# A change to a kernel

A Trainium2 kernel in Tile for eight cores. Each change is traced through the code before it is run; then its result is given, and at the end why.

## The inputs

From the reference program:

~~~python
D_MODEL = 1024
BATCH = 1
SEQ = 256
DEPTH = 1
CHUNK = 64
MIX_W = D_MODEL
POOL_W = MIX_W // 2
CONV_W = MIX_W - POOL_W
POOL_WINDOWS = (2, 4, 8, 16)
N_POOL_GROUPS = len(POOL_WINDOWS)
POOL_GROUP_W = POOL_W // N_POOL_GROUPS
N_CONV_GROUPS = 4
CONV_K = 3
IN_PROJ_W = POOL_W + 3 * CONV_W
MEM_LEN = 256
N_XHEADS = 4
XHEAD_DIM = D_MODEL // N_XHEADS
N_EXPERTS = 32
TOP_K = 4
D_FF = D_MODEL
SWIGLU_LIMIT = 7.0
SWIGLU_ALPHA = 1.702
EXPERT_BLOCK = 256
RMS_EPS = 1e-5
kernel_name = "hybrid_pool_conv_xattn_moe_encoder"
_drawn_inputs = setup_float32
def setup_float32(seed: int = 0) -> dict:
    key = jax.random.key(0)
    ks = jax.random.split(key, 24)
    f32 = jnp.float32
    nrm = lambda k, shape, scale: jax.random.normal(k, shape, f32) * scale
    gain = lambda k, shape: 1.0 + 0.05 * jax.random.normal(k, shape, f32)
    L = DEPTH
    return {
        "x": jax.random.normal(ks[0], (BATCH, SEQ, D_MODEL), f32),
        "mem": jax.random.normal(ks[1], (BATCH, MEM_LEN, D_MODEL), f32),
        "g_mix": gain(ks[2], (L, D_MODEL)),
        "w_in": nrm(ks[3], (L, D_MODEL, IN_PROJ_W), D_MODEL ** -0.5),
        "w_pool": nrm(ks[4], (L, N_POOL_GROUPS, POOL_GROUP_W, POOL_GROUP_W), POOL_GROUP_W ** -0.5),
        "pool_scale": 1.0 + 0.1 * jax.random.normal(ks[5], (L, POOL_W), f32),
        "conv_w": nrm(ks[6], (L, CONV_K, CONV_W), CONV_K ** -0.5),
        "w_out": nrm(ks[7], (L, MIX_W, D_MODEL), MIX_W ** -0.5),
        "g_xattn": gain(ks[8], (L, D_MODEL)),
        "g_mem": gain(ks[9], (L, D_MODEL)),
        "w_q": nrm(ks[10], (L, D_MODEL, D_MODEL), D_MODEL ** -0.5),
        "w_k": nrm(ks[11], (L, D_MODEL, D_MODEL), D_MODEL ** -0.5),
        "w_v": nrm(ks[12], (L, D_MODEL, D_MODEL), D_MODEL ** -0.5),
        "w_o": nrm(ks[13], (L, D_MODEL, D_MODEL), D_MODEL ** -0.5),
        "g_moe": gain(ks[14], (L, D_MODEL)),
        "w_router": nrm(ks[15], (L, D_MODEL, N_EXPERTS), D_MODEL ** -0.5),
        "b_router": nrm(ks[16], (L, N_EXPERTS), 0.01),
        "w_gate_up": nrm(ks[17], (L, N_EXPERTS, D_MODEL, 2 * D_FF), D_MODEL ** -0.5),
        "b_gate_up": nrm(ks[18], (L, N_EXPERTS, 2 * D_FF), 0.01),
        "w_down": nrm(ks[19], (L, N_EXPERTS, D_FF, D_MODEL), D_FF ** -0.5),
        "b_down": nrm(ks[20], (L, N_EXPERTS, D_MODEL), 0.01),
        "g_final": gain(ks[21], (D_MODEL,)),
    }
def setup_float32(seed=0):
    import zlib
    import numpy as np
    out = dict(_drawn_inputs(seed))
    spreads = {}
    factors = {'g_xattn': 3.219,
     'g_mem': 4.112,
     'b_gate_up': 35.745,
     'b_down': 40.721,
     'g_moe': 2.812,
     'b_router': 7.214}
    for name, (base, spread) in spreads.items():
        noise = np.random.default_rng([zlib.crc32(name.encode()), seed]).standard_normal(out[name].shape)
        drawn = base * np.exp(spread * noise) if base else spread * noise
        out[name] = __import__('jax').numpy.asarray(drawn.astype(out[name].dtype))
    for name, factor in factors.items():
        out[name] = (out[name] * factor).astype(out[name].dtype)
    return out
def setup_inputs():
    return {k: jnp.asarray(v).astype(jnp.bfloat16) for k, v in setup_float32(0).items()}
~~~

## The kernel

This version passes the check below. Parts that the changes do not touch are left out, as marked.

~~~python
import concourse.bass as bass
import concourse.tile as tile
from concourse import mybir
BF = mybir.dt.bfloat16
F16 = mybir.dt.float16
F32 = mybir.dt.float32
I32 = mybir.dt.int32
# ... lines 8 to 13 stand in the diff
RING = 28
A8 = ("core_a", "core_b", "hbm")
A4 = ("core_a", "core_b")
def input_shard_spec():
    return {
        "w_pool": (None, A4, "hbm", None),
        "pool_scale": (None, A4),
        "conv_w": (None, None, A8),
        "w_q": (None, None, A4),
        "w_k": (None, None, A4),
        "w_v": (None, None, A4),
        "w_o": (None, A4, None),
        "w_gate_up": (None, A8, None, None),
        "b_gate_up": (None, A8, None),
        "w_down": (None, A8, None, None),
    }
def kernel(tc, ins, outs):
    nc = tc.nc
    out = outs[0]
    PE, DVE, ACT, POOL, SP = nc.tensor, nc.vector, nc.scalar, nc.gpsimd, nc.sync
    pid_sp = SP.partition_id()
    pid_v = DVE.partition_id()
    groups = [list(range(8))]
    def bc(ap, dim, n):
        a = ap.unsqueeze(dim)
        shape = list(a.shape)
        shape[dim] = n
        return a.broadcast_to(shape)
    with (
        tc.sbuf_pool(name="keep", bufs=1) as kp,
# ... lines 44 to 49 stand in the diff
        def res(shape=(128, 512), dt=F32, name="res"):
            return ps.tile(list(shape), dt, name=name, tag="res", bufs=2)
        def misc(shape=(128, 512), dt=F32, name="misc"):
            return ps.tile(list(shape), dt, name=name, tag="misc", bufs=2)
        def gu(shape=(128, 512), dt=F32, name="gu"):
# ... lines 55 to 80 stand in the diff
            SP.dma_start(out=wi[:, :, s * 64:(s + 1) * 64], in_=w_in_v[:, :, bass.ds(pid_sp * 64 + s * 512, 64)])
# ... lines 82 to 89 stand in the diff
        SP.dma_start(out=woc[0:64, :], in_=ins["w_out"][0, bass.ds(pid_sp * 64 + 512, 64), :])
        mem = slot()[:].rearrange("p (a d) -> p a d", a=2)
        SP.dma_start(out=mem, in_=ins["mem"][0].rearrange("(a p) d -> p a d", p=128))
        wkk = slot()[:].rearrange("p (k n) -> p k n", k=8)
        SP.dma_start(out=wkk, in_=ins["w_k"][0].rearrange("(k p) n -> p k n", p=128))
        wvv = slot()[:].rearrange("p (k n) -> p k n", k=8)
        SP.dma_start(out=wvv, in_=ins["w_v"][0].rearrange("(k p) n -> p k n", p=128))
        wqq = slot()[:].rearrange("p (k n) -> p k n", k=8)
        SP.dma_start(out=wqq, in_=ins["w_q"][0].rearrange("(k p) n -> p k n", p=128))
        woo = slot()[:].rearrange("p (k n) -> p k n", k=2)
        SP.dma_start(out=woo, in_=ins["w_o"][0].rearrange("(k p) n -> p k n", p=128))
        gxa = kp.tile([128, 1024], BF, name="gxa")
        POOL.dma_start(out=gxa[:], in_=bc(ins["g_xattn"][0, :], 0, 128))
        wr = kp.tile([128, 8, 32], BF, name="wr")
        POOL.dma_start(out=wr[:], in_=ins["w_router"][0].rearrange("(k p) n -> p k n", p=128))
# ... lines 105 to 118 stand in the diff
        rb_ = kp.tile([128, 4096], BF, name="recvb")
        ab_ = kp.tile([128, 2112], BF, name="gathb")
        part1 = pb_[:].rearrange("p (a d) -> p a d", a=2)
        recv1 = rb_[:].rearrange("p (a d) -> p a d", a=2)
        hn2a = ab_[:, 0:2048]
        part3 = pb_[:, 0:1024].bitcast(F16)
        recv3 = rb_[:, 0:1024].bitcast(F16)
        part5 = pb_[:, 0:2048].rearrange("p (a d) -> p a d", a=2)
        recv5 = rb_[:, 0:2048].rearrange("p (a d) -> p a d", a=2)
        hn3a = ab_[:, 0:2112].rearrange("p (a d) -> p a d", a=2)
        fin = ab_[:, 0:2048].rearrange("p (a d) -> p a d", a=2)
# ... lines 130 to 139 stand in the diff
                jk = wk.tile([128, 1024], BF, name="jk")
                ACT.activation(jk[:], src[:, tt, :], ACTF.Square, accum_out=ss[:, tt:tt + 1])
            ms = wk.tile([128, 2], F32, name=name + "_ms")
            POOL.tensor_scalar(ms[:], ss[:], 1.0 / 1024, EPS, ALU.mult, ALU.add)
# ... lines 144 to 192 stand in the diff
        for tt in range(2):
# ... lines 194 to 206 stand in the diff
        d2 = wk.tile([128, 256], BF, name="d2")
        ACT.copy(d2[0:64, :], pd[:])
# ... lines 209 to 230 stand in the diff
                pb = (big, gu)[tt](name="pb")
# ... lines 232 to 242 stand in the diff
            if i < 8:
                src = ins["w_gate_up"][0, e, i * 128:(i + 1) * 128, :]
                d = SP.dma_start(out=t[:], in_=src)
            else:
                src = ins["w_down"][0, e, (i - 8) * 256:(i - 7) * 256, :].rearrange("(a p) d -> p a d", p=128)
                d = SP.dma_start(out=t[:].rearrange("p (a d) -> p a d", a=2), in_=src)
            if len(hist) >= DEPTH:
                tc.add_manual_dep(d.ins, hist[-DEPTH].ins.name,
                                  mybir.DependencyInfo(mybir.DependencyClass.Sync, mybir.DependencyReason.DATA),
                                  reason="load depth")
            hist.append(d)
            return t
        A2A = "R (S t) a d -> S (R t) a d"
        AG = "R (a t) d -> S (R t) a d"
        with tc.collective(replica_groups=groups, sems=6, shared_outs=[rb_[:], ab_[:]]) as cc:
            s1, s2, s3, s4, s5, s6 = cc.sems
            def a2a(dst, src, sem, pat=A2A, buf=None):
                n = cc.remote_dma_broadcast_einops(dst, src, remote_sem=sem, rearrange=pat, sizes={"t": 16})
                cc.wait_inc(sem, n, acquire=[(rb_ if buf is None else buf)[:]])
            def ag(dst, src, sem):
# ... lines 263 to 314 stand in the diff
                    jk = wk.tile([128, 512], BF, name="jkq", tag="kb", bufs=10)
                    ACT.activation(jk[0:n, :], pr[h][0:n, :], ACTF.Square, accum_out=ss[0:n, h:h + 1])
                ms = wk.tile([128, 1], F32, name=name + "_ms")
                DVE.tensor_scalar(ms[0:n, :], ss[0:n, 0:1], ss[0:n, 1:2], 1024 * EPS, ALU.add, ALU.add)
# ... lines 319 to 329 stand in the diff
                    c = hl * 1024 + h * 512
                    PE.matmul(pr[h][:], sel[:, tt, :], recv1[:, tt, c:c + 512], start=False, stop=i == 3,
                              skip_group_check=True)
            r1 = rows_square(pr, 128, "h1")
            gx32 = gxa
            for h in range(2):
                hs = slice(h * 512, (h + 1) * 512)
                hg = wk.tile([128, 512], F32, name="hg", bufs=2)
                DVE.scalar_tensor_tensor(hg[:], pr[h][:], r1[:, 0:1], gx32[:, hs], ALU.mult, ALU.mult)
# ... lines 339 to 345 stand in the diff
            for h in range(4):
                pt = big((128, 2, 2, 128), BF, name="ptq")
                for k2 in range(2):
                    kt = h * 2 + k2
                    for hl in range(2):
                        PE.transpose(pt[:, k2, hl, :], hn2a[:, hl * 1024 + kt * 128:hl * 1024 + (kt + 1) * 128], ident[:])
                if h % 2 == 0:
                    DVE.tensor_copy(hT[:, 2 * h:2 * h + 2, :, :], pt[:])
                else:
                    ACT.copy(hT[:, 2 * h:2 * h + 2, :, :], pt[:])
            for i in range(16):
                kt, hl = i // 2, i % 2
                for dt_ in range(2):
                    PE.matmul(pqs[dt_][:], wqq[:, kt, dt_ * 128:(dt_ + 1) * 128], hT[:, kt, hl, :], start=i == 0, stop=i == 15)
            for dt_ in range(2):
                ACT.activation(qT[:, dt_, 0, :], pqs[dt_][:], ACTF.Copy, scale=0.0625)
                DVE.scalar_tensor_tensor(qT[:, dt_, 1, :], pqs[dt_][:], 0.0625, qT[:, dt_, 0, :], ALU.mult, ALU.subtract)
            psc = big((128, 256), name="psc")
            terms = [(dt_, a, b) for a, b in ((0, 0), (0, 1), (1, 0)) for dt_ in range(2)]
            for i, (dt_, a, b) in enumerate(terms):
                PE.matmul(psc[:], qT[:, dt_, a, :], kT[:, dt_, b, :], start=i == 0, stop=i == 5)
            nm = wk.tile([128, 1], F32, name="nm")
            sm = wk.tile([128, 1], F32, name="sm")
            rs = wk.tile([128, 1], F32, name="rs")
            DVE.tensor_reduce(nm[:], psc[:], AX.X, ALU.max, negate=True)
            pe_ = wk.tile([128, 256], F16, name="pe")
            ACT.activation(pe_[:], psc[:], ACTF.Exp, bias=nm[:, 0:1], accum_out=sm[:, 0:1])
            ppt = misc((128, 2, 128), F16, name="ppt")
            for mt in range(2):
                PE.transpose(ppt[:, mt, :], pe_[:, mt * 128:(mt + 1) * 128], identh[:])
            pT = kp.tile([128, 2, 128], F16, name="pT")
            DVE.tensor_copy(pT[:], ppt[:])
            DVE.reciprocal(rs[:], sm[:])
            po = misc((128, 2, 128), name="po")
            for dt_ in range(2):
                for mt in range(2):
                    PE.matmul(po[:, dt_, :], vv[:, mt, dt_ * 128:(dt_ + 1) * 128], pT[:, mt, :], start=mt == 0, stop=mt == 1)
            oT = wk.tile([128, 2, 128], F16, name="oT")
            DVE.tensor_copy(oT[:, 0, :], po[:, 0, :])
            ACT.copy(oT[:, 1, :], po[:, 1, :])
            for h in range(2):
                pb = (big, gu)[h](name="pb3")
                for kt in range(2):
                    PE.matmul(pb[:], oT[:, kt, :], woo[:, kt, h * 512:(h + 1) * 512], start=kt == 0, stop=kt == 1)
                o = part3[:, h * 512:(h + 1) * 512]
                if h == 0:
                    DVE.tensor_scalar(o, pb[:], rs[:, 0:1], None, ALU.mult)
# ... lines 393 to 410 stand in the diff
            hq = wk.tile([32, 1024], F32, name="hq")
            h2 = wk.tile([32, 1024], F32, name="h2")
            r2s = wk.tile([32, 1], F32, name="r2s")
            DVE.tensor_scalar(r2s[:], r2[0:32, :], 32.0, None, ALU.mult)
            DVE.tensor_scalar(hq[:, 0:512], pr[0][0:32, :], r2s[:, 0:1], None, ALU.mult)
            ACT.activation(hq[:, 512:1024], pr[1][0:32, :], ACTF.Copy, scale=r2s[:, 0:1])
            p3 = misc((128, 8, 32), name="p3")
            for kt in range(8):
                PE.transpose(p3[:, kt, :], hq[:, kt * 128:(kt + 1) * 128], identf[0:32, 0:32])
            h3T = kT[:].rearrange("p a b c -> p (a b c)")[:, 0:512].bitcast(F32).rearrange("p (k t) -> p k t", k=8)
            DVE.tensor_copy(h3T, p3[:])
            pl = misc((32, 32), name="pl")
            for kt in range(8):
                PE.matmul(pl[:], h3T[:, kt, :], wrf[:, kt, :], start=kt == 0, stop=False)
            PE.matmul(pl[:], onef[0:1, 0:32], brf[:], start=False, stop=True)
            ACT.copy(hn3s[:, 0:1024], hq[:])
            for h in range(2):
                DVE.tensor_copy(h2[:, h * 512:(h + 1) * 512], pr[h][0:32, :])
            lg = wk.tile([32, 32], F32, name="lg")
            DVE.tensor_copy(lg[:], pl[:])
            m8 = wk.tile([32, 8], F32, name="m8")
            DVE.max(m8[:], lg[:])
            nm0 = wk.tile([32, 1], F32, name="nm0")
            DVE.tensor_scalar(nm0[:], m8[:, 0:1], -1.0, None, ALU.mult)
            ex = wk.tile([32, 32], F32, name="ex")
            ACT.activation(ex[:], lg[:], ACTF.Exp, bias=nm0[:, 0:1])
            em = wk.tile([32, 32], F32, name="em")
            es = wk.tile([32, 1], F32, name="es")
            DVE.scalar_tensor_tensor(em[:], lg[:], m8[:, 3:4], ex[:], ALU.is_ge, ALU.mult, accum_out=es[:])
            er = wk.tile([32, 1], F32, name="er")
            DVE.reciprocal(er[:], es[:])
            DVE.tensor_scalar(hn3s[:, 1024:1056], em[:], er[:, 0:1], None, ALU.mult)
            ag(hn3a, hn3s, s4)
            pgt = misc((32, 32), BF, name="pgt")
            PE.transpose(pgt[:], hn3s[:, 1024:1056], ident[0:32, 0:32])
            gt = wk.tile([32, 32], BF, name="gt")
            DVE.tensor_copy(gt[:], pgt[:])
            myg = wk.tile([128, 2, 4], F32, name="myg")
            DVE.tensor_copy(myg[:], hn3a[:, :, bass.ds(pid_v * 4 + 1024, 4)])
            msk = wk.tile([128, 2, 4], BF, name="msk")
            DVE.tensor_scalar(msk[:], myg[:], 0.0, None, ALU.is_gt)
            ppos = misc((128, 2, 4), name="ppos")
            PE.matmul(ppos[:, 0, :], tri[:], msk[:, 0, :], start=True, stop=True)
            PE.matmul(ppos[:, 1, :], ones[:], msk[:, 0, :], start=True, stop=False)
            PE.matmul(ppos[:, 1, :], tri[:], msk[:, 1, :], start=False, stop=True)
            pos = wk.tile([128, 2, 4], F32, name="pos")
            DVE.tensor_scalar(pos[:], msk[:], -1024.0, 1024.0, ALU.mult, ALU.add)
            DVE.tensor_tensor(pos[:], pos[:], ppos[:], ALU.add)
            P = wk.tile([128, 2, 4, CAP], BF, name="P", tag="kb", bufs=10)
            for tt in range(2):
                DVE.tensor_tensor(P[:, tt, :, :], bc(rowi[:, 0:CAP], 1, 4),
                                  bc(pos[:, tt, :], 2, CAP), ALU.is_equal)
            xg = T2[:].rearrange("p k h t -> p (k h t)")[:, 0:2048].rearrange("p (k e c) -> p k e c", k=8, e=4)
            for k2 in range(4):
                px = (big, gu)[k2 % 2]((128, 2, 4 * CAP), name="px")
                for kk in range(2):
                    kt = k2 * 2 + kk
                    for tt in range(2):
                        PE.matmul(px[:, kk, :], hn3a[:, tt, kt * 128:(kt + 1) * 128],
                                  P[:, tt, :, :].rearrange("p e c -> p (e c)"),
                                  start=tt == 0, stop=tt == 1)
                for kk in range(2):
                    kt = k2 * 2 + kk
                    g = gT[:, 24 + kt:25 + kt]
                    o = xg[:, kt, :, :].rearrange("p e c -> p (e c)")
                    if kk == 0:
                        DVE.tensor_scalar(o, px[:, kk, :], g, None, ALU.mult)
                    else:
                        ACT.activation(o, px[:, kk, :], ACTF.Copy, scale=g)
            GT = kp.tile([128, 4, 2, 128], BF, name="GT")[:]
            pG = misc((128, 4, 2, 128), BF, name="pG")
            for tt in range(2):
                Pg = wk.tile([128, 4, 2, CAP], BF, name="Pg", tag="kb", bufs=10)
                for dup in range(2):
                    DVE.tensor_tensor(Pg[:, :, dup, :], P[:, tt, :, :], bc(myg[:, tt, :], 2, CAP), ALU.mult)
                for e in range(4):
                    PE.transpose(pG[:, e, tt, :], Pg[:, e, :, :].rearrange("p a c -> p (a c)"), ident[:])
            DVE.tensor_copy(GT, pG[:])
            gus = T1[:].rearrange("p k h t -> p (k h t)").bitcast(F32)
            gl, ul, sg = gus[:, 0:512], gus[:, 512:1024], gus[:, 1024:1536]
            acc = None
            for e in range(4):
                w = [load_chunk(e, i) for i in range(12)]
                pg = gu(name="pg")
                pu = gu(name="pu")
                for o, dst in ((0, pg), (1024, pu)):
                    for ft in range(8):
                        PE.matmul(dst[:, ft * CAP:(ft + 1) * CAP], bgu[:, o + ft * 128:o + (ft + 1) * 128], esel[:, e, :],
                                  start=ft == 0, stop=False, skip_group_check=True)
                for kt in range(8):
                    for o, dst in ((0, pg), (1024, pu)):
                        for ft in range(8):
                            PE.matmul(dst[:, ft * CAP:(ft + 1) * CAP], w[kt][:, o + ft * 128:o + (ft + 1) * 128],
                                      xg[:, kt, e, :], start=False, stop=kt == 7, skip_group_check=True)
                DVE.tensor_scalar(gl, pg[:], 7.0, None, ALU.min)
                ACT.activation(sg, gl, ACTF.Sigmoid, scale=1.702)
                DVE.tensor_scalar(ul, pu[:], 7.0, -7.0, ALU.min, ALU.max)
                DVE.scalar_tensor_tensor(ul, ul, 1.0, gl, ALU.add, ALU.mult)
                av = wk.tile([128, 8, CAP], BF, name="av", tag="kb", bufs=10)
                DVE.tensor_tensor(av[:].rearrange("p f c -> p (f c)"), ul, sg, ALU.mult)
                py = misc((128, 512), name="py")
                for ft in range(8):
                    for dh in range(2):
                        PE.matmul(py[dh * 64:(dh + 1) * 64, :], av[:, ft, :],
                                  w[8 + ft // 2][:, (ft % 2) * 1024 + dh * 512:(ft % 2) * 1024 + (dh + 1) * 512],
                                  start=ft == 0, stop=ft == 7, tile_position=(0, dh * 64))
                ysb = wk.tile([128, 512], BF, name="ysb", tag="kb", bufs=10)
                DVE.tensor_copy(ysb[:, 0:256], py[:, 0:256])
                ACT.copy(ysb[:, 256:512], py[:, 256:512])
                if acc is None:
                    acc = [[f(name="acc") for _ in range(2)] for f in (res, big)]
                for tt in range(2):
                    for dh in range(2):
                        PE.matmul(acc[tt][dh][:], GT[dh * 64:(dh + 1) * 64, e, tt, :], ysb[dh * 64:(dh + 1) * 64, :],
                                  start=e == 0, stop=e == 3, tile_position=(dh * 64, 0))
            for tt in range(2):
                for dh in range(2):
# ... lines 528 to 530 left out
                    else:
                        ACT.copy(o, acc[tt][dh][:])
            a2a(recv5, part5, s5)
            prf = [gu(name="prf") for _ in range(2)]
            for h in range(2):
                hs = slice(h * 512, (h + 1) * 512)
                PE.matmul(prf[h][0:32, :], identf[0:32, 0:32], h2[:, hs], start=True, stop=False, skip_group_check=True)
                PE.matmul(prf[h][0:32, :], gt[:], bdn[:, hs], start=False, stop=False, skip_group_check=True)
            for h in range(2):
                for tt in range(2):
                    PE.matmul(prf[h][0:32, :], sel[:, tt, 0:32], recv5[:, tt, h * 512:(h + 1) * 512], start=False,
                              stop=tt == 1, skip_group_check=True)
            r3 = rows_square(prf, 32, "h3")
            for h in range(2):
                hs = slice(h * 512, (h + 1) * 512)
                DVE.scalar_tensor_tensor(outs_[:, hs], prf[h][0:32, :], r3[0:32, 0:1], gfin[:, hs], ALU.mult, ALU.mult)
            ag(fin, outs_, s6)
        SP.dma_start(out=out[0].rearrange("(a p) d -> p a d", p=128), in_=fin)
~~~

## The check

Each version is built for the chip and then run in the instruction-level simulator with its race detector on. The run must end, and the outputs must be finite and agree with the reference within bounds. A version can fail by a data race, a semaphore race, a deadlock, NaN or inf, wrong values, a read of memory that it has not written, or a refusal by the build. The simulator fills memory that was never written with NaN and refuses most reads of bytes that still belong to an earlier tile. Tile gives a tile its slot at its first write; tiles of one tag take their slots in the order in which the code first writes them, while other ready work may be reordered; a deadlock over slots is found when the kernel is built.

## Change 1, to the kernel above

~~~diff
--- before.py
+++ after.py
@@ -8,6 +8,7 @@
 ALU = mybir.AluOpType
 ACTF = mybir.ActivationFunctionType
 AX = mybir.AxisListType
+ET = mybir.EngineType
 EPS = 1e-5
 CAP = 64
 DEPTH = 3
@@ -44,6 +45,7 @@
         tc.sbuf_pool(name="wk", bufs=1) as wk,
         tc.sbuf_pool(name="ring", bufs=RING) as ring,
         tc.psum_pool(name="ps", bufs=1) as ps,
+        tc.manual_schedule(engines={ET.PE, ET.DVE, ET.Activation, ET.Pool}),
     ):
         def big(shape=(128, 512), dt=F32, name="big"):
             return ps.tile(list(shape), dt, name=name, tag="big", bufs=2)
@@ -55,26 +57,26 @@
             return ps.tile(list(shape), dt, name=name, tag="gu", bufs=2)
         def slot():
             return ring.tile([128, 2048], BF, name="w")
-        ident = kp.tile([128, 128], BF, name="ident")
-        identf = kp.tile([128, 128], F32, name="identf")
-        identh = kp.tile([128, 128], F16, name="identh")
         rowi = kp.tile([128, 256], F32, name="rowi")
         coli = kp.tile([128, 1], F32, name="coli")
         pi = kp.tile([128, 1], I32, name="pi")
-        vec = kp.tile([64, 128], BF, name="vec")
-        DVE.memset(vec[:], 0.0)
+        veca = kp.tile([32, 128], BF, name="veca")
+        vecb = kp.tile([64, 128], BF, name="vecb")
+        wtab = kp.tile([128, 8], F32, name="wtab")
+        negh = kp.tile([128, 2], F32, name="negh")
+        DVE.memset(veca[:], 0.0)
+        DVE.memset(vecb[:], 0.0)
         x = slot()[:].rearrange("p (a d) -> p a d", a=2)
         for tt in range(2):
             SP.dma_start(out=x[:, tt, :], in_=ins["x"][0, tt * 128:(tt + 1) * 128, :])
-        ACT.dma_start(out=vec[0:8, :], in_=ins["g_mix"][0].rearrange("(r c) -> r c", c=128))
-        ACT.dma_start(out=vec[32:33, :], in_=ins["pool_scale"][0:1, :])
-        ACT.dma_start(out=vec[33:36, 0:64], in_=ins["conv_w"][0])
+        ACT.dma_start(out=veca[0:8, :], in_=ins["g_mix"][0].rearrange("(r c) -> r c", c=128))
+        ACT.dma_start(out=vecb[32:33, :], in_=ins["pool_scale"][0:1, :])
+        ACT.dma_start(out=vecb[33:36, 0:64], in_=ins["conv_w"][0])
         POOL.iota(rowi[:], [[1, 256]], base=0, channel_multiplier=0, allow_small_or_imprecise_dtypes=True)
         POOL.iota(coli[:], [[1, 1]], base=0, channel_multiplier=1, allow_small_or_imprecise_dtypes=True)
         POOL.iota(pi[:], [[1, 1]], base=0, channel_multiplier=1)
-        DVE.tensor_scalar(ident[:], rowi[:, 0:128], coli[:, 0:1], None, ALU.is_equal)
-        negh = kp.tile([128, 2], F32, name="negh")
-        DVE.memset(negh[:], -0.5)
+        for i in range(4):
+            POOL.memset(wtab[:, 2 * i:2 * i + 2], float(2 ** (i + 1)))
         wi = slot()[:].rearrange("p (k n) -> p k n", k=8)
         w_in_v = ins["w_in"][0].rearrange("(k p) n -> p k n", p=128)
         for s in range(4):
@@ -82,8 +84,8 @@
         wpl = kp.tile([128, 128], BF, name="wpl")
         POOL.dma_start(out=wpl[0:64, :], in_=ins["w_pool"][0, 0])
         POOL.dma_start(out=wpl[64:128, :], in_=ins["w_pool"][0, 0])
-        POOL.dma_start(out=vec[16:24, :], in_=ins["g_mem"][0].rearrange("(r c) -> r c", c=128))
-        POOL.dma_start(out=vec[24:32, :], in_=ins["g_moe"][0].rearrange("(r c) -> r c", c=128))
+        POOL.dma_start(out=vecb[16:24, :], in_=ins["g_mem"][0].rearrange("(r c) -> r c", c=128))
+        POOL.dma_start(out=vecb[24:32, :], in_=ins["g_moe"][0].rearrange("(r c) -> r c", c=128))
         wo2 = slot()
         wop, woc = wo2[:, 0:1024], wo2[:, 1024:2048]
         SP.dma_start(out=wop, in_=ins["w_out"][0, bass.ds((pid_sp // 2) * 128, 128), :])
@@ -105,14 +107,10 @@
         brt = kp.tile([1, 32], BF, name="brt")
         POOL.dma_start(out=brt[:], in_=ins["b_router"][0:1, :])
         bgu = kp.tile([128, 2048], BF, name="bgu")
-        POOL.memset(bgu[:], 0.0)
-        POOL.dma_start(out=bgu[0:4, :], in_=ins["b_gate_up"][0])
-        POOL.tensor_scalar(gxa[:], gxa[:], 32.0, None, ALU.mult)
         bdn = kp.tile([32, 1024], BF, name="bdn")
+        gfin = kp.tile([32, 1024], BF, name="gfin")
         POOL.dma_start(out=bdn[:], in_=ins["b_down"][0])
-        gfin = kp.tile([32, 1024], BF, name="gfin")
         POOL.dma_start(out=gfin[:], in_=bc(ins["g_final"][:], 0, 32))
-        POOL.tensor_scalar(gfin[:], gfin[:], 32.0, None, ALU.mult)
         T1 = kp.tile([128, 8, 2, 256], BF, name="T1")
         T2 = kp.tile([128, 8, 2, 256], BF, name="T2")
         pb_ = kp.tile([128, 4096], BF, name="partb")
@@ -130,10 +128,38 @@
         hn2r = kp.tile([128, 2048], BF, name="hn2r")
         outs_ = hn2r[0:32, 0:1024]
         hn3s = hn2r[0:32, 0:1056]
-        pv = misc((128, 64), BF, name="pv")
-        PE.transpose(pv[:], vec[:], ident[0:64, 0:64])
+        ident = kp.tile([128, 128], BF, name="ident")
+        identf = kp.tile([128, 128], F32, name="identf")
+        identh = kp.tile([128, 128], F16, name="identh")
+        band = kp.tile([128, 2, 256], BF, name="band")
+        inv = kp.tile([128, 256], F32, name="inv")
+        pidf = kp.tile([128, 1], F32, name="pidf")
+        winf = kp.tile([128, 1], F32, name="winf")
+        gTa = kp.tile([128, 32], F32, name="gTa")
         gT = kp.tile([128, 64], F32, name="gT")
-        DVE.tensor_copy(gT[:], pv[:])
+        sel = kp.tile([128, 2, 128], BF, name="sel")
+        selx = kp.tile([128, 2, 128], BF, name="selx")
+        sel3 = kp.tile([128, 128], BF, name="sel3")
+        tri = kp.tile([128, 128], BF, name="tri")
+        ones = kp.tile([128, 128], BF, name="ones")
+        onef = kp.tile([128, 128], F32, name="onef")
+        esel = kp.tile([128, 4, CAP], BF, name="esel")
+        wrf = kp.tile([128, 8, 32], F32, name="wrf")
+        brf = kp.tile([1, 32], F32, name="brf")
+        DVE.memset(negh[:], -0.5)
+        DVE.tensor_scalar(ident[:], rowi[:, 0:128], coli[:, 0:1], None, ALU.is_equal)
+        DVE.tensor_copy(identf[:], ident[:])
+        DVE.tensor_copy(pidf[:], rowi[:, bass.ds(pid_v, 1)])
+        DVE.tensor_copy(winf[:], wtab[:, bass.ds(pid_v, 1)])
+        cnt = wk.tile([128, 256], F32, name="cnt", tag="kb", bufs=10)
+        DVE.tensor_scalar(cnt[:, 0:128], rowi[:, 0:128], 1.0, winf[:, 0:1], ALU.add, ALU.min)
+        bz = wk.tile([128, 2, 256], F32, name="bz")
+        dd, m2 = bz[:, 0, :], bz[:, 1, :]
+        DVE.tensor_scalar(dd[:, 0:144], rowi[:, 0:144], coli[:, 0:1], None, ALU.subtract)
+        DVE.tensor_scalar(m2[:, 0:144], dd[:, 0:144], 0.0, None, ALU.is_ge)
+        DVE.scalar_tensor_tensor(m2[:, 0:144], dd[:, 0:144], winf[:, 0:1], m2[:, 0:144], ALU.is_lt, ALU.mult)
+        DVE.memset(band[:, 0, 144:256], 0.0)
+        DVE.tensor_copy(band[:, 0, 128:144], m2[:, 128:144])
         def rows_rstd(src, name):
             ss = wk.tile([128, 2], F32, name=name + "_ss")
             for tt in range(2):
@@ -144,49 +170,43 @@
             r = wk.tile([128, 2], F32, name=name + "_r")
             POOL.tensor_tensor(r[:], ms[:], negh[:], ALU.pow)
             return r
-        def gained_transpose(src, gcol, dst):
+        def raw_transpose(src):
+            pts = []
             for h in range(4):
-                pt = big((128, 2, 256), BF, name="pt")
-                for k2 in range(2):
-                    kt = h * 2 + k2
-                    for tt in range(2):
+                pt = (big, misc)[h % 2]((128, 2, 256), BF, name="pt")
+                for tt in range(2):
+                    for k2 in range(2):
+                        kt = h * 2 + k2
                         PE.transpose(pt[:, k2, tt * 128:(tt + 1) * 128], src[:, tt, kt * 128:(kt + 1) * 128], ident[:])
-                for k2 in range(2):
-                    kt = h * 2 + k2
-                    g = gT[:, gcol + kt:gcol + kt + 1]
-                    ACT.activation(dst[:, kt, 0, :], pt[:, k2, :], ACTF.Copy, scale=g)
-                    DVE.scalar_tensor_tensor(dst[:, kt, 1, :], pt[:, k2, :], g, dst[:, kt, 0, :], ALU.mult, ALU.subtract)
-        gained_transpose(x, 0, T1[:])
+                pts.append(pt)
+            return pts
+        def gained(pts, gain, dst):
+            for kt in range(8):
+                p = pts[kt // 2][:, kt % 2, :]
+                g = gain[:, kt:kt + 1]
+                ACT.activation(dst[:, kt, 0, :], p, ACTF.Copy, scale=g)
+                DVE.scalar_tensor_tensor(dst[:, kt, 1, :], p, g, dst[:, kt, 0, :], ALU.mult, ALU.subtract)
+        xpt = raw_transpose(x)
+        pva = gu((128, 32), BF, name="pva")
+        PE.transpose(pva[:], veca[:], ident[0:32, 0:32])
+        DVE.tensor_copy(gTa[:], pva[:])
+        gained(xpt, gTa, T1[:])
         rx = rows_rstd(x, "x")
+        POOL.tensor_copy(woc[64:128, :], woc[0:64, :])
         pin = [gu((128, 256), name="pin") for _ in range(2)]
         for kt in range(8):
             for hl in range(2):
                 for tt in range(2):
                     PE.matmul(pin[tt][:], T1[:, kt, hl, tt * 128:(tt + 1) * 128], wi[:, kt, :],
                               start=kt == 0 and hl == 0, stop=kt == 7 and hl == 1)
-        pidf = kp.tile([128, 1], F32, name="pidf")
-        wtab = kp.tile([128, 8], F32, name="wtab")
-        winf = kp.tile([128, 1], F32, name="winf")
-        for i in range(4):
-            POOL.memset(wtab[:, 2 * i:2 * i + 2], float(2 ** (i + 1)))
-        DVE.tensor_copy(pidf[:], rowi[:, bass.ds(pid_v, 1)])
-        DVE.tensor_copy(winf[:], wtab[:, bass.ds(pid_v, 1)])
-        band = kp.tile([128, 2, 256], BF, name="band")
-        inv = kp.tile([128, 256], F32, name="inv")
-        cnt = wk.tile([128, 256], F32, name="cnt", tag="kb", bufs=10)
-        DVE.tensor_scalar(cnt[:], rowi[:], 1.0, winf[:, 0:1], ALU.add, ALU.min)
-        DVE.reciprocal(inv[:, 0:16], cnt[:, 0:16])
-        DVE.tensor_scalar(inv[:, 16:256], rowi[:, 16:256], 0.0, inv[:, 15:16], ALU.mult, ALU.add)
-        for st in range(2):
-            dd = wk.tile([128, 256], F32, name="dd", tag="kb", bufs=10)
-            m1 = wk.tile([128, 256], F32, name="m1", tag="kb", bufs=10)
-            DVE.tensor_scalar(dd[:], rowi[:], coli[:, 0:1], float(st * 128), ALU.subtract, ALU.subtract)
-            DVE.scalar_tensor_tensor(m1[:], dd[:], 0.0, cnt[:], ALU.is_equal, ALU.mult)
-            m2 = wk.tile([128, 256], F32, name="m2", tag="kb", bufs=10)
-            DVE.tensor_scalar(m2[:], dd[:], 0.0, None, ALU.is_ge)
-            DVE.scalar_tensor_tensor(m2[:], dd[:], winf[:, 0:1], m2[:], ALU.is_lt, ALU.mult)
-            DVE.tensor_tensor(band[:, st, :], m2[:], m1[:], ALU.subtract)
-        DVE.tensor_copy(identf[:], ident[:])
+        pvb = misc((128, 64), BF, name="pvb")
+        PE.transpose(pvb[:], vecb[:], ident[0:64, 0:64])
+        DVE.tensor_copy(gT[:], pvb[:])
+        m1 = wk.tile([128, 128], F32, name="m1", tag="kb", bufs=10)
+        DVE.scalar_tensor_tensor(m1[:], dd[:, 0:128], 0.0, cnt[:, 0:128], ALU.is_equal, ALU.mult)
+        DVE.tensor_tensor(band[:, 0, 0:128], m2[:, 0:128], m1[:], ALU.subtract)
+        DVE.scalar_tensor_tensor(band[:, 1, 128:256], dd[:, 0:128], 0.0, winf[:, 0:1].broadcast_to([128, 128]), ALU.is_equal, ALU.mult)
+        DVE.tensor_tensor(band[:, 1, 128:256], m2[:, 0:128], band[:, 1, 128:256], ALU.subtract)
         uu = wk.tile([128, 2, 2, 64], BF, name="u")
         zg = wk.tile([128, 2, 128], F32, name="zg", tag="kb", bufs=10)
         gcs = wk.tile([128, 2, 64], F32, name="gcs")
@@ -194,13 +214,16 @@
             r = rx[:, tt:tt + 1]
             ACT.activation(uu[:, tt, 0, :], pin[tt][:, 0:64], ACTF.Copy, scale=r)
             DVE.scalar_tensor_tensor(uu[:, tt, 1, :], pin[tt][:, 0:64], r, uu[:, tt, 0, :], ALU.mult, ALU.subtract)
+        for tt in range(2):
+            r = rx[:, tt:tt + 1]
             ACT.activation(gcs[:, tt, :], pin[tt][:, 128:192], ACTF.Copy, scale=r)
+            ACT.activation(zg[:, tt, 64:128], pin[tt][:, 64:128], ACTF.Copy, scale=r)
             DVE.scalar_tensor_tensor(zg[:, tt, 0:64], pin[tt][:, 192:256], r, gcs[:, tt, :], ALU.mult, ALU.mult)
-            ACT.activation(zg[:, tt, 64:128], pin[tt][:, 64:128], ACTF.Copy, scale=r)
         pd = misc((64, 256), name="pd")
-        for i in range(4):
-            st, hl = i // 2, i % 2
-            PE.matmul(pd[:], uu[:, st, hl, :], band[:, st, :], start=i == 0, stop=i == 3)
+        for hl in range(2):
+            PE.matmul(pd[:], uu[:, 0, hl, :], band[:, 0, :], start=hl == 0, stop=False)
+        for hl in range(2):
+            PE.matmul(pd[:, 128:256], uu[:, 1, hl, :], band[:, 1, 128:256], start=False, stop=hl == 1)
         pz = big((128, 256), name="pz")
         for tt in range(2):
             PE.transpose(pz[:, tt * 128:(tt + 1) * 128], zg[:, tt, :], identf[:])
@@ -209,22 +232,24 @@
         DVE.tensor_tensor(d2[64:128, :], pd[:], d2[0:64, :], ALU.subtract)
         pp = misc((128, 256), name="pp")
         PE.matmul(pp[:], wpl[:], d2[:], start=True, stop=True)
+        DVE.reciprocal(inv[:, 0:16], cnt[:, 0:16])
+        DVE.tensor_scalar(inv[:, 16:256], rowi[:, 16:256], 0.0, inv[:, 15:16], ALU.mult, ALU.add)
+        zc = wk.tile([64, 256], F32, name="zc", tag="kb", bufs=10)
+        ACT.activation(zc[:], pz[0:64, :], ACTF.Copy, scale=gT[0:64, 35:36])
+        gbT = wk.tile([64, 256], F32, name="gbT", tag="kb", bufs=10)
+        ACT.copy(gbT[:], pz[64:128, :])
         ypf = wk.tile([128, 256], F32, name="ypf", tag="kb", bufs=10)
         yp = wk.tile([128, 2, 256], BF, name="yp", tag="kb", bufs=10)
         DVE.scalar_tensor_tensor(ypf[:], pp[:], gT[:, 32:33], inv[:], ALU.mult, ALU.mult)
         ACT.copy(yp[:, 0, :], ypf[:])
-        DVE.tensor_tensor(yp[:, 1, :], ypf[:], yp[:, 0, :], ALU.subtract)
-        gbT = wk.tile([64, 256], F32, name="gbT", tag="kb", bufs=10)
-        ACT.copy(gbT[:], pz[64:128, :])
-        zc = wk.tile([64, 256], F32, name="zc", tag="kb", bufs=10)
-        DVE.tensor_scalar(zc[:], pz[0:64, :], gT[0:64, 35:36], None, ALU.mult)
         DVE.scalar_tensor_tensor(zc[:, 1:256], pz[0:64, 0:255], gT[0:64, 34:35], zc[:, 1:256], ALU.mult, ALU.add)
         DVE.scalar_tensor_tensor(zc[:, 2:256], pz[0:64, 0:254], gT[0:64, 33:34], zc[:, 2:256], ALU.mult, ALU.add)
+        DVE.tensor_tensor(yp[:, 1, :], ypf[:], yp[:, 0, :], ALU.subtract)
         DVE.tensor_tensor(zc[:], zc[:], gbT[:], ALU.mult)
         yc = wk.tile([128, 256], BF, name="yc")
         ACT.copy(yc[0:64, :], zc[:])
         DVE.tensor_tensor(yc[64:128, :], zc[:], yc[0:64, :], ALU.subtract)
-        POOL.tensor_copy(woc[64:128, :], woc[0:64, :])
+        pbs = []
         for tt in range(2):
             ts_ = slice(tt * 128, (tt + 1) * 128)
             for h in range(2):
@@ -232,11 +257,32 @@
                 hs = slice(h * 512, (h + 1) * 512)
                 PE.matmul(pb[:], yp[:, 0, ts_], wop[:, hs], start=True, stop=False)
                 PE.matmul(pb[:], yp[:, 1, ts_], wop[:, hs], start=False, stop=False)
-                PE.matmul(pb[:], yc[:, ts_], woc[:, hs], start=False, stop=True)
-                hi = part1[:, tt, h * 512:(h + 1) * 512]
-                lo = part1[:, tt, 1024 + h * 512:1024 + (h + 1) * 512]
-                ACT.copy(hi, pb[:])
-                DVE.tensor_tensor(lo, pb[:], hi, ALU.subtract)
+                pbs.append((pb, ts_, hs))
+        for pb, ts_, hs in pbs:
+            PE.matmul(pb[:], yc[:, ts_], woc[:, hs], start=False, stop=True)
+        for i, (pb, ts_, hs) in enumerate(pbs):
+            tt, h = i // 2, i % 2
+            hi = part1[:, tt, h * 512:(h + 1) * 512]
+            lo = part1[:, tt, 1024 + h * 512:1024 + (h + 1) * 512]
+            ACT.copy(hi, pb[:])
+            DVE.tensor_tensor(lo, pb[:], hi, ALU.subtract)
+        p16 = wk.tile([128, 2], I32, name="p16")
+        pm16 = wk.tile([128, 2], F32, name="pm16")
+        pxo = wk.tile([128, 1], F32, name="pxo")
+        DVE.tensor_single_scalar(p16[:, 0:1], pi[:], 15, ALU.bitwise_and)
+        DVE.tensor_single_scalar(p16[:, 1:2], pi[:], 31, ALU.bitwise_and)
+        DVE.tensor_copy(pm16[:], p16[:])
+        DVE.scalar_tensor_tensor(pxo[:], pidf[:], -16.0, coli[:], ALU.mult, ALU.add)
+        row16 = rowi[:, 0:16]
+        for m in (sel, selx):
+            DVE.memset(m[:], 0.0)
+        for t in range(2):
+            for m, c in ((selx, pxo[:, 0:1]), (sel, pm16[:, 0:1])):
+                o = m[:, t, :].rearrange("p (g a t) -> p g a t", a=2, t=16)[:, :, t, :]
+                DVE.tensor_scalar(o, bc(row16, 1, 4), c, None, ALU.is_equal)
+        DVE.tensor_scalar(sel3[:].rearrange("p (g t) -> p g t", t=32), bc(rowi[:, 0:32], 1, 4), pm16[:, 1:2], None, ALU.is_equal)
+        DVE.tensor_scalar(gxa[:], gxa[:], 32.0, None, ALU.mult)
+        DVE.tensor_copy(identh[:], ident[:])
         hist = []
         def load_chunk(e, i):
             t = slot()
@@ -263,52 +309,21 @@
                 n = cc.remote_dma_broadcast_einops(dst, src, remote_sem=sem, repeat=AG, sizes={"t": 16})
                 cc.wait_inc(sem, n, acquire=[ab_[:]])
             a2a(recv1, part1, s1)
+            POOL.memset(onef[:], 1.0)
+            mpt = raw_transpose(mem)
+            gained(mpt, gT[:, 16:24], T2[:])
             rm = rows_rstd(mem, "m")
-            gained_transpose(mem, 16, T2[:])
-            onef = kp.tile([128, 128], F32, name="onef")
-            POOL.memset(onef[:], 1.0)
-            prb = misc((128, 256), name="prb")
-            rmb = wk.tile([128, 256], F32, name="rmb", tag="kb", bufs=10)
-            for tt in range(2):
-                dg = wk.tile([128, 128], F32, name="dg", bufs=2)
-                POOL.tensor_scalar(dg[:], identf[:], rm[:, tt:tt + 1], None, ALU.mult)
-                PE.matmul(prb[:, tt * 128:(tt + 1) * 128], onef[:], dg[:], start=True, stop=True)
-            DVE.tensor_copy(rmb[:], prb[:])
+            pr = [res(name="pr") for _ in range(2)]
+            for h in range(2):
+                for tt in range(2):
+                    PE.matmul(pr[h][:], selx[:, tt, :], x[:, tt, h * 512:(h + 1) * 512], start=tt == 0, stop=False,
+                              skip_group_check=True)
             kT = kp.tile([128, 2, 2, 256], BF, name="kT")
-            for dt_ in range(2):
-                pk = gu((128, 256), name="pk")
-                for i in range(16):
-                    kt, hl = i // 2, i % 2
-                    PE.matmul(pk[:], wkk[:, kt, dt_ * 128:(dt_ + 1) * 128], T2[:, kt, hl, :], start=i == 0, stop=i == 15)
-                kf = wk.tile([128, 256], F32, name="kf", tag="kb", bufs=10)
-                DVE.tensor_tensor(kf[:], pk[:], rmb[:], ALU.mult)
-                ACT.copy(kT[:, dt_, 0, :], kf[:])
-                DVE.tensor_tensor(kT[:, dt_, 1, :], kf[:], kT[:, dt_, 0, :], ALU.subtract)
-            vv = kp.tile([128, 2, 256], F16, name="vv")
-            for mt in range(2):
-                pvv = gu((128, 256), name="pvv")
-                for i in range(16):
-                    kt, hl = i // 2, i % 2
-                    PE.matmul(pvv[:], T2[:, kt, hl, mt * 128:(mt + 1) * 128], wvv[:, kt, :], start=i == 0, stop=i == 15)
-                ACT.activation(vv[:, mt, :], pvv[:], ACTF.Copy, scale=rm[:, mt:mt + 1])
-            sel = kp.tile([128, 2, 128], BF, name="sel")
-            selx = kp.tile([128, 2, 128], BF, name="selx")
-            sel3 = kp.tile([128, 128], BF, name="sel3")
-            p16 = wk.tile([128, 2], I32, name="p16")
-            pm16 = wk.tile([128, 2], F32, name="pm16")
-            DVE.tensor_single_scalar(p16[:, 0:1], pi[:], 15, ALU.bitwise_and)
-            DVE.tensor_single_scalar(p16[:, 1:2], pi[:], 31, ALU.bitwise_and)
-            DVE.tensor_copy(pm16[:], p16[:])
-            pxo = wk.tile([128, 1], F32, name="pxo")
-            DVE.scalar_tensor_tensor(pxo[:], pidf[:], -16.0, coli[:], ALU.mult, ALU.add)
-            row16 = rowi[:, 0:16]
-            for m in (sel, selx):
-                DVE.memset(m[:], 0.0)
-            for t in range(2):
-                for m, c in ((selx, pxo[:, 0:1]), (sel, pm16[:, 0:1])):
-                    o = m[:, t, :].rearrange("p (g a t) -> p g a t", a=2, t=16)[:, :, t, :]
-                    DVE.tensor_scalar(o, bc(row16, 1, 4), c, None, ALU.is_equal)
-            DVE.tensor_scalar(sel3[:].rearrange("p (g t) -> p g t", t=32), bc(rowi[:, 0:32], 1, 4), pm16[:, 1:2], None, ALU.is_equal)
+            pks = [gu((128, 256), name="pk") for _ in range(2)]
+            for i in range(16):
+                kt, hl = i // 2, i % 2
+                for dt_ in range(2):
+                    PE.matmul(pks[dt_][:], wkk[:, kt, dt_ * 128:(dt_ + 1) * 128], T2[:, kt, hl, :], start=i == 0, stop=i == 15)
             def rows_square(pr, n, name):
                 ss = wk.tile([128, 2], F32, name=name + "_ss")
                 for h in range(2):
@@ -319,11 +334,6 @@
                 r = wk.tile([128, 1], F32, name=name + "_r")
                 POOL.tensor_tensor(r[0:n, :], ms[0:n, :], negh[0:n, 0:1], ALU.pow)
                 return r
-            pr = [res(name="pr") for _ in range(2)]
-            for h in range(2):
-                for tt in range(2):
-                    PE.matmul(pr[h][:], selx[:, tt, :], x[:, tt, h * 512:(h + 1) * 512], start=tt == 0, stop=False,
-                              skip_group_check=True)
             for h in range(2):
                 for i in range(4):
                     tt, hl = i // 2, i % 2
@@ -339,7 +349,25 @@
                 ACT.copy(hn2r[:, hs], hg[:])
                 DVE.tensor_tensor(hn2r[:, 1024 + h * 512:1024 + (h + 1) * 512], hg[:], hn2r[:, hs], ALU.subtract)
             a2a(hn2a, hn2r[:], s2, "R (S t) d -> S (R t) d", ab_)
-            DVE.tensor_copy(identh[:], ident[:])
+            prb = misc((128, 256), name="prb")
+            rmb = wk.tile([128, 256], F32, name="rmb", tag="kb", bufs=10)
+            for tt in range(2):
+                dg = wk.tile([128, 128], F32, name="dg", bufs=2)
+                DVE.tensor_scalar(dg[:], identf[:], rm[:, tt:tt + 1], None, ALU.mult)
+                PE.matmul(prb[:, tt * 128:(tt + 1) * 128], onef[:], dg[:], start=True, stop=True)
+            DVE.tensor_copy(rmb[:], prb[:])
+            for dt_ in range(2):
+                kf = wk.tile([128, 256], F32, name="kf", tag="kb", bufs=10)
+                DVE.tensor_tensor(kf[:], pks[dt_][:], rmb[:], ALU.mult)
+                ACT.copy(kT[:, dt_, 0, :], kf[:])
+                DVE.tensor_tensor(kT[:, dt_, 1, :], kf[:], kT[:, dt_, 0, :], ALU.subtract)
+            vv = kp.tile([128, 2, 256], F16, name="vv")
+            for mt in range(2):
+                pvv = big((128, 256), name="pvv")
+                for i in range(16):
+                    kt, hl = i // 2, i % 2
+                    PE.matmul(pvv[:], T2[:, kt, hl, mt * 128:(mt + 1) * 128], wvv[:, kt, :], start=i == 0, stop=i == 15)
+                ACT.activation(vv[:, mt, :], pvv[:], ACTF.Copy, scale=rm[:, mt:mt + 1])
             qT = kp.tile([128, 2, 2, 128], BF, name="qT")
             hT = T1[:].rearrange("p k h t -> p (k h t)")[:, 0:2048].rearrange("p (k h t) -> p k h t", k=8, h=2)
             pqs = [gu((128, 128), name="pq") for _ in range(2)]
@@ -393,18 +421,16 @@
                 else:
                     ACT.activation(o, pb[:], ACTF.Copy, scale=rs[:, 0:1])
             a2a(recv3, part3, s3, "R (S t) d -> S (R t) d")
-            tri = kp.tile([128, 128], BF, name="tri")
-            ones = kp.tile([128, 128], BF, name="ones")
             POOL.tensor_scalar(tri[:], rowi[:, 0:128], coli[:, 0:1], None, ALU.is_gt)
             POOL.memset(ones[:], 1.0)
-            esel = kp.tile([128, 4, CAP], BF, name="esel")
+            POOL.tensor_tensor(wrf[:], wr[:], bc(gT[:, 24:32], 2, 32), ALU.mult)
+            POOL.tensor_copy(brf[:], brt[:])
+            POOL.memset(bgu[:], 0.0)
+            POOL.dma_start(out=bgu[0:4, :], in_=ins["b_gate_up"][0])
             for e in range(4):
-                POOL.tensor_scalar(esel[:, e, :], rowi[:, 0:CAP], 0.0, coli[:, 0:1], ALU.mult, ALU.add)
-                POOL.tensor_scalar(esel[:, e, :], esel[:, e, :], float(e), None, ALU.is_equal)
-            wrf = kp.tile([128, 8, 32], F32, name="wrf")
-            POOL.tensor_tensor(wrf[:], wr[:], bc(gT[:, 24:32], 2, 32), ALU.mult)
-            brf = kp.tile([1, 32], F32, name="brf")
-            POOL.tensor_copy(brf[:], brt[:])
+                DVE.tensor_scalar(esel[:, e, :], rowi[:, 0:CAP], 0.0, coli[:, 0:1], ALU.mult, ALU.add)
+                DVE.tensor_scalar(esel[:, e, :], esel[:, e, :], float(e), None, ALU.is_equal)
+            DVE.tensor_scalar(gfin[:], gfin[:], 32.0, None, ALU.mult)
             for h in range(2):
                 PE.matmul(pr[h][:], sel3[:], recv3[:, h * 512:(h + 1) * 512], start=False, stop=True, skip_group_check=True)
             r2 = rows_square(pr, 32, "h2")
~~~

### Trace

1. The diff in order, without judgement.
 - `ET` and `tc.manual_schedule(engines={PE, DVE, Activation, Pool})`: those four engines keep code order; SP stays free.
 - `vec` splits into `veca` [32,128] and `vecb` [64,128]; `wtab` and `negh` move up; `bgu` memset and DMA and the `gxa`, `gfin` scalings move.
 - Constant tiles are declared earlier. `cnt` is filled on 128 columns; `dd`, `m2` become halves of a new wk tile `bz` [128,2,256] F32 with its own tag.
 - `raw_transpose` plus `gained` use tags big and misc; `pva` is on gu, `pvb` on misc; `gTa` is new.
 - `band`, `pd`, `zc`, `inv` and the `pb` loop are rearranged.
 - `sel`, `selx`, `sel3`, `identh` come before the collective; `pks`, `prb`, `pvv` are reordered.
 - `esel` and the `gxa`, `gfin` scaling go to DVE; `bgu` is loaded after the third exchange.

2. PSUM slots under fixed order: can PE wait on a tile whose reader stands behind a later PE instruction? `xpt` takes big, misc, big, misc. `pva` is gu 1, `pin` is gu 2 and 3; `pin[1]` waits on `DVE.tensor_copy(gTa[:], pva[:])`, which needs only the `pva` transpose. `pvb` (misc 3) waits on `gained`. `pz` is big 3, and `pb` tiles 0 and 1 are big 4 and 5: tile 1 waits for the `pz` readers, namely `zc`, `gbT` and two DVE updates, all ahead of `yp[:, 1, :]` and fed by earlier PE work. The four `pb` groups sit in four banks. No cycle here.

3. The later slots: `mpt` takes big and misc after the `pb`, `pd` and `pp` readers. `pks` takes gu after `pbs[2]`, `pbs[3]`. `prb` is the next misc and `pvv` the next two big, after `gained(mpt, ...)`. `pqs` (gu) waits for the `kf` reads of `pks`, which need `prb`, issued earlier on PE. `acc` on res waits for the `pr` readers, whose last are the `h2` copies, well before. The ring has 8 early slots and 48 chunks in 28 slots; chunk 21 needs any one free slot, and an early tile such as `x` is last read by the `selx` matmuls, independent of any chunk. This closes as well.

4. kb, 10 buffers: `cnt`, `m1`, `zg`, `zc`, `gbT`, `ypf`, `yp`, two `jkq`, `rmb`, then `kf` as tile 11. Tile 11 needs one free slot; `cnt`, for one, is last read by `DVE.reciprocal(inv[:, 0:16], cnt[:, 0:16])`, earlier on DVE. Free.

5. Does the shortened band keep its values? For st=0, `dd = col - p`; at column 144 and p=127 it is 17, above the largest window 16, so `DVE.memset(band[:, 0, 144:256], 0.0)` is exact. Columns 128:144 hold m2 only, since dd is at least 1 there. For st=1 and columns 128:256, dd equals `dd[:, 0:128]`, and the count is min(col+1, win) = win, the `winf` broadcast. `band[:, 1, 0:128]` stays unwritten, and the matmul reads only `band[:, 1, 128:256]`. Old columns 0:128 of st=1 were zero, so `pd` is unchanged.

6. `pd` accumulation: the `start` matmul covers columns 0:256 of one bank, then hl=1 adds, then columns 128:256 add twice with bits set. By the Trainium skill's PSUM page a matmul without `first_mm` adds where the bit is set, so the sums are right. `stop` falls on half the columns without `skip_group_check`; the page says `last_mm` has no effect on hardware. Whether a group check objects to a half-width stop is not shown.

7. Names and first writes: `gTa` columns 0:8 carry g_mix; `gT` columns 16:24, 24:32, 32 and 33:36 come from `vecb` rows 16 to 35, DMA-written over the memset. `wtab` has 8 columns from four memsets of 2 and is read at `pid_v` 0 to 7. `identf` precedes `dg`; `onef` precedes `prb`; `bgu` rows 0:4 follow its memset and precede the bias matmuls. GpSimd touches no PSUM in the added lines. ACT may read `pz` with a pointer scale. All written in time.

8. Space: `bz` adds 2048 bytes per partition, `veca`+`vecb` 256 more than `vec`, `gTa` 128, so growth is 2432. All tile declarations are visible in the listing and diff, so the sum can be formed, with small tiles padded to 32 bytes.
 - kp: rowi 1024, coli, pi, wtab, negh, pidf, winf 192, veca+vecb 512, wpl 256, gxa 2048, wr 512, brt 64, bgu 4096, bdn and gfin 4096, T1 and T2 16384, partb and recvb 16384, gathb 4224, hn2r 4096: 53888.
 - ident, identf, identh 1024, band and inv 2048, gTa and gT 384, sel, selx, sel3 1280, tri, ones, onef 1024, esel 512, wrf and brf 1152: 7424. kT 2048, vv 1024, qT 1024, pT 512, GT 2048: 6656. kp total 67968.
 - ring: 28 × 4096 = 114688; running 182656.
 - wk: kb 10240, jk 2048, five sets of ss, ms, r 480, bz 2048, u, gcs, d2, yc 2048, p16, pm16, pxo 96, hg 2 × 2048, dg 2 × 512, nm, sm, rs 96, pe and oT 1024, hq 4096, h2 4096: 31392.
 - small router tiles (r2s, lg, m8, nm0, ex, em, es, er, gt, myg, msk, pos): 704.
 - total 182656 + 31392 + 704 = 214752.

9. The limit: the Trainium skill's SBUF page gives 224 KiB active less 16 KiB of DMA-descriptor scratch, about 208 KiB, which is 212992 bytes. The earlier version sums to 214752 − 2432 = 212320, 672 bytes under it. The new one is 1760 over. Could padding explain it? About 30 small tiles padded by at most 28 bytes give under 900 bytes, so the total stays above. Could `bz` share a slot? It is `wk.tile([128, 2, 256], F32, name="bz")` with no shared tag, so it owns 2048 bytes, while the kb tag keeps its ten 1024-byte slots. The old `dd` and `m2` lived in those slots at no extra cost. No ring slot is given back: `RING = 28` stands.

10. Exchanges: each of s1 to s6 is used once, and the collective order s1, s2, s3, s4, s5, s6 is untouched. The work placed after each exchange waits only on earlier work, so the fixed order adds no cross-core cycle that the lines show. Moving the `sel` family ahead of the collective only delays DVE.

11. Weighing: ordering, slots, values and first writes close. The space sum does not: 214752 against roughly 212992, with the earlier version fitting by less than the growth. Allocation would be settled at build, before any run. The uncertainty is the "about" in the limit. The forecast is a refusal for SBUF space; the half-width `stop` of `pd` is a lesser doubt.

Verdict before the run: the build refuses it (chance of passing: 33 in 100).

### Result

The version was refused by the build.

~~~text
ValueError: Not enough space for pool "ring" with 112 kb per partition, max_allocated=0 in MemoryType.SB. There was 110.125 kb per partition left
Pool allocated at kernel.py:53
~~~

## Trying a fix

Steps 8 and 9 found this: pool "ring" wants 112 kb and 110.125 kb is left, 1920 bytes short, with `bz` owning 2048. Repair: put `dd` and `m2` back in the 1024-byte `kb` slots, keeping `RING = 28` and the shortened columns.

~~~diff
--- before.py
+++ after.py
@@ -154,6 +154,6 @@
         cnt = wk.tile([128, 256], F32, name="cnt", tag="kb", bufs=10)
         DVE.tensor_scalar(cnt[:, 0:128], rowi[:, 0:128], 1.0, winf[:, 0:1], ALU.add, ALU.min)
-        bz = wk.tile([128, 2, 256], F32, name="bz")
-        dd, m2 = bz[:, 0, :], bz[:, 1, :]
+        dd = wk.tile([128, 144], F32, name="dd", tag="kb", bufs=10)
+        m2 = wk.tile([128, 144], F32, name="m2", tag="kb", bufs=10)
         DVE.tensor_scalar(dd[:, 0:144], rowi[:, 0:144], coli[:, 0:1], None, ALU.subtract)
         DVE.tensor_scalar(m2[:, 0:144], dd[:, 0:144], 0.0, None, ALU.is_ge)
~~~

Dropping `bz` frees 2048 bytes against a shortfall of 1920, so 128 remain. The `kb` order becomes `cnt`, `dd`, `m2`, `m1`, `zg`, `zc`, `gbT`, `ypf`, `yp`, `jkq`; the second `jkq`, `rmb` and both `kf` need freed slots, and the last reads of the first four stand far earlier. No read passes column 144. The half-width `stop` of `pd` and the fixed order, neither reached by this build, remain the main risks. Chance of passing: 72 in 100.

The patched version passed the check.

The run confirms that moving `dd` and `m2` closes the shortage, and that the half-width `stop` of `pd` and the fixed order pass the check. It does not test the 128 spare bytes singly; the patched version was not run on a chip. The patch cures the fault and gives up only two uses of rotating `kb` slots. The forecast's "neither reached by this build" is unproven: the message shows only where the build stopped.

## Why change 1 failed

A pool is refused when its bytes per partition exceed what is left, a rule that comes from the build's message; pools "keep" and "wk" precede "ring". Before the change, `dd` and `m2` rotated through slots of tag "kb" that `yp`, `zg` and `P` need anyway, so they cost nothing extra. The earlier kernel had 512 bytes spare, growth less shortfall, an inference that no message prints.

On a chip. The build refuses this version, so no program exists and nothing reaches a chip.

The trace in hindsight. Steps 8 and 9 decided it and reached the real cause. Step 9 is false in two figures. "1760 over": the message gives 114688 − 112768 = 1920. "672 bytes under": with growth 2432 that becomes 512. Step 8's items recount to 214752; the 160-byte gap lies in the assumed limit, which is stated only as about 208 KiB, or in bytes that no printed line shows. The forecast held because growth exceeded either margin. The doubt in steps 6 and 11 over the half-width `stop` of `pd` is settled for the build and simulator: the patched version keeps those matmuls. It keeps the fixed order and slot sequences of steps 2 to 4 too, apart from two more "kb" tiles, without a deadlock.

To carry over. When a change gives a scratch tile its own tag instead of a rotating shared one, in a kernel whose pools nearly fill SBUF, add its full bytes per partition to the sum and compare the growth with the spare bytes, counting small splits such as `veca`, `vecb` and `gTa`.
